# A change to a kernel

A Trainium2 kernel in raw Bass. Each change is traced through the code before it is run; then its result is given, and at the end why.

## The inputs

From the reference program:

~~~python
D_MODEL = 1024
BATCH = 1
SEQ = 256
DEPTH = 2
CHUNK = 128
N_SGU_GROUPS = 8
SGU_WIDTH = D_MODEL
SGU_GROUP = SGU_WIDTH // N_SGU_GROUPS
DIFF_HEAD_DIM = 64
N_DIFF_HEADS = D_MODEL // (2 * DIFF_HEAD_DIM)
DIFF_QK_WIDTH = N_DIFF_HEADS * 2 * DIFF_HEAD_DIM
DIFF_V_WIDTH = N_DIFF_HEADS * 2 * DIFF_HEAD_DIM
Q_BLOCK = 128
ROPE_THETA = 10000.0
N_BRANCH = 2
IN_WIDTH = 2 * SGU_WIDTH + 2 * DIFF_QK_WIDTH + DIFF_V_WIDTH + N_BRANCH * D_MODEL
SPLITS = [SGU_WIDTH, 2 * SGU_WIDTH, 2 * SGU_WIDTH + DIFF_QK_WIDTH,
          2 * SGU_WIDTH + 2 * DIFF_QK_WIDTH,
          2 * SGU_WIDTH + 2 * DIFF_QK_WIDTH + DIFF_V_WIDTH]
D_FF = 2816
ALPHA = (2.0 * DEPTH) ** 0.25
BETA = (8.0 * DEPTH) ** -0.25
LN_EPS = 1e-5
CHUNK_2 = 64
HEAD_DIM = 64
NORM_EPS = 1e-6
D_RWKV = D_MODEL // 2
N_RWKV_HEADS = D_RWKV // HEAD_DIM
D_CONV = D_MODEL // 2
CONV_WIDTH = 31
LORA_DECAY = 64
LORA_ICLR = 64
LORA_GATE = 128
GN_EPS = 1e-5 * HEAD_DIM
CONV_LN_EPS = 1e-5
N_C_LAYERS = DEPTH // 2
def setup_inputs(seed=0):
    out = dict(first_inputs(seed))
    for name, value in second_inputs(seed + 1).items():
        if name != "x":
            out[name + "_2"] = value
    return out
def setup_inputs(seed=0):
    import zlib
    import numpy as np
    out = dict(_drawn_inputs(seed))
    spreads = {}
    factors = {'gate_b': 8.0,
     'sgu_ln_g': 8.0,
     'sgu_ln_b': 8.0,
     'sgu_b': 8.0,
     'diff_ln_g': 8.0,
     'a_lnx_g_2': 4.812,
     'a_lnx_b_2': 3.525,
     'b_ln_g_2': 3.396,
     'b_ln_b_2': 3.613,
     'c_q_norm_g_2': 7.673,
     'c_k_norm_g_2': 8.0}
    for name, (base, spread) in spreads.items():
        noise = np.random.default_rng([zlib.crc32(name.encode()), seed]).standard_normal(out[name].shape)
        drawn = base * np.exp(spread * noise) if base else spread * noise
        out[name] = __import__('jax').numpy.asarray(drawn.astype(out[name].dtype))
    for name, factor in factors.items():
        out[name] = (out[name] * factor).astype(out[name].dtype)
    return out
~~~

## The kernel

This version passes the check below. Parts that the changes do not touch are left out, as marked.

~~~python
import math
from contextlib import ExitStack, contextmanager
import numpy as np
import concourse.bass as bass
import concourse.mybir as mybir
P = 128
T = 256
TB = T // P
D = 1024
KT = D // P
FF = 2816
STEP = 256
STEPS = FF // STEP
DEPTH = 2
HALF = 512
SLOTS = 6
UNIT = 2048
LN_EPS = 1e-5
RMS_EPS = 1e-6
ALPHA = (2.0 * DEPTH) ** 0.25
GROUPS = 8
DHEADS = 8
HD = 64
ROPE_THETA = 10000.0
NEG = -1e30
IN1 = 7168
COL_U, COL_Q, COL_V, COL_G = 0, 2048, 4096, 5120
RH = 8
LORA = 256
RW = 512
# ... lines 31 to 36 stand in the diff
DIFF_GENS = (11, 7)
class Counts:
    def __init__(self, engine, held):
        self.engine, self.held, self.loops = engine, held, []
        self.seen = {n: 1 for n in STARTED}
    def so_far(self, name):
        v = self.seen.get(name, 0)
        for i, per_pass in self.loops:
            if per_pass.get(name, 0):
                v = i * per_pass[name] + v
        return v
    def count(self, name, k=1):
        self.seen[name] = self.seen.get(name, 0) + k
    def next(self, name, k=1):
        self.count(name, k)
        return self.so_far(name)
    def hold(self):
        self.engine.sem_inc(self.held, 1)
    @contextmanager
    def loop(self, n, which):
        per_pass = PER_PASS.get(which, {})
        before = dict(self.seen)
        self.hold()
        with self.engine.Fori(0, n) as i:
            self.loops.append((i, per_pass))
            yield i
            self.loops.pop()
        grew = {k: v - before.get(k, 0) for k, v in self.seen.items() if v != before.get(k, 0)}
        assert grew == per_pass, (which, grew)
        for k, v in grew.items():
            self.seen[k] = before.get(k, 0) + n * v
PER_PASS = {
    "sp ffn": {"lo0": 1, "lo1": 1, "lo2": 1},
    "act ffn": {"ld0": 32, "used0": 1, "ld1": 32, "used1": 1, "ht_tr": 1, "ld2": 16, "used2": 1},
    "dve ffn": {"hi0": 1, "used0": 1, "lo0": 1, "hi1": 1, "used1": 1, "lo1": 1, "h_silu": 2, "ht_hi": 1, "hi2": 1, "used2": 1,
        "lo2": 1},
    "pe ffn": {"lo0": 1, "lo1": 1, "h_ready": 1, "ht_ready": 1, "lo2": 1},
}
USED = ("x", "w_in", "gate_b", "sgu_ln_g", "sgu_ln_b", "sgu_w", "sgu_b", "lam", "diff_ln_g", "w_branch", "w_out",
        "ffn_w1", "ffn_w3", "ffn_w2", "ln_g", "ln_b",
        "norm_gains_2", "ffn_w_gate_2", "ffn_w_up_2", "ffn_w_down_2", "a_w_in_2", "a_shift_mu_2",
        "a_decay_up_2", "a_decay_base_2", "a_iclr_up_2", "a_iclr_base_2", "a_gate_up_2", "a_k_k_2", "a_k_a_2",
        "a_r_k_2", "a_lnx_g_2", "a_lnx_b_2", "b_conv_w_2", "b_conv_b_2", "b_ln_g_2", "b_ln_b_2", "ab_w_out_2",
        "c_w_in_2", "c_forget_bias_2", "c_q_norm_g_2", "c_k_norm_g_2", "c_w_out_2")
def program(nc, a, out):
    f32, f32r, bf16 = mybir.dt.float32, mybir.dt.float32r, mybir.dt.bfloat16
    ACT = mybir.ActivationFunctionType
    ALU = mybir.AluOpType
    X = mybir.AxisListType.X
    ds = bass.ds
    ctx = ExitStack()
    ctx.enter_context(nc.allow_non_contiguous_dma("small parameters"))
# ... lines 89 to 94 left out
    wh = [sb(f"wh{s}", [P, UNIT], f32r)[:, :] for s in range(4)]
# ... lines 96 to 103 left out
    hTh = [sb("hTh", [P, 2, T], f32r)]
    hTl = [sb("hTl", [P, 2, T], f32r)]
# ... lines 106 to 117 left out
    bank = [ctx.enter_context(nc.psum_tensor(f"bank{i}", [P, HALF], f32)) for i in range(8)]
    def part(at, *shape):
        n = int(np.prod(shape))
# ... lines 121 to 131 left out
    for s, (f_at, h_at, l_at) in enumerate(((4096, 6144, 8192), (0, 10240, 12288)), 4):
        wf.append(part(f_at, UNIT))
        wh.append(over(f"wh{s}", h_at, UNIT)[:, :])
        wl.append(over(f"wl{s}", l_at, UNIT)[:, :])
    hTh.append(over("hTh1", 2048, 2, T))
    hTl.append(over("hTl1", 2560, 2, T))
# ... lines 138 to 166 left out
    negm_wide, identb = negm_f.bitcast(bf16), identb_f.bitcast(bf16)
    negm = negm_wide[:, P:T]
# ... lines 169 to 171 left out
    new("held", "start_ld", "const_ld", "warm", "zeros", "first_hi", "first_lo", "half", "pre_var", "pre_rstd")
# ... lines 173 to 181 left out
    new("sq", "x_new", "done", "head_var", "head_rstd", "c_ld", "sel_ready", "fsq", "fabs", "fln", "cumT_ready", "eT1_tr", "eT1_ready")
# ... lines 183 to 188 left out
    SEM = {n: ctx.enter_context(nc.semaphore(n)) for n in names}
# ... lines 190 to 212 left out
    k_grams = [part(at, 4, 2, P) for at in (0, 1024, 4096, 5120)]
    b_grams = [part(at, 4, P) for at in (10240, 10752, 8192, 8704)]
    w_s = part(13312, TB, RW)
    u_s = part(2048, TB, RW)
    y_rwkv = part(6144, TB, RW)
    y_conv = part(7168, TB, RW)
    y_sq = part(9216, TB, RW)
    yflat = y[:, :, :].rearrange("p b n -> p (b n)")
    def two(t):
        return t.rearrange("p (b n) -> p b n", b=TB)
    lora_q, lora_p, lora_m = (two(yflat[:, j * 512:(j + 1) * 512]) for j in range(3))
    loraT = yflat[:, 1536:2048].rearrange("p (w t) -> p w t", w=2)
    gluT = yflat[:, 0:4 * (CONV - 1 + T)].rearrange("p (c t) -> p c t", c=4)
    conv_g = yflat[:, 1152:1152 + RW]
    lora_up = hid[:, :, :].rearrange("p b n -> p (b n)")
    gate_up = sil[:, :, :].rearrange("p b n -> p (b n)")
    lnx_g, lnx_b = lora_up, gate_up
    k_k, k_a = (nc.alloc_sbuf_tensor_at(f"row{j}", [P, RW], f32, offset=hT_at + 4 * RW * j)[:, :] for j in range(2))
    mu_v, r_k = k_k, k_a
    gflat = gains[:, :, :].rearrange("p a n -> p (a n)")
    pair_t, pair_m = gflat[:, 0:P], gflat[:, P:2 * P]
    merge_m = [pair_m] + [gflat[:, (2 + m) * P:(3 + m) * P] for m in range(6)]
    gram_m = gflat[:, 8 * P:10 * P].rearrange("p (w t) -> p w t", w=2)
    cum_in, cum_ex = gflat[:, 10 * P:11 * P], gflat[:, 11 * P:12 * P]
    tot_m = gflat[:, 12 * P:12 * P + 2]
    h_sum, h_rstd, bonus = (gflat[:, 1544 + 16 * j:1560 + 16 * j] for j in range(3))
    tot_s = gflat[:, 1592:1596]
    state = k_k.rearrange("p (q n) -> p q n", q=4)
    N_t, D_t, DT_t, Z_t = ([wf[s][:, g * HALF:(g + 1) * HALF].rearrange("p (a t) -> p a t", a=4) for g in range(4)]
                           for s in (0, 3, 2, 1))
    rows_T = [nc.alloc_sbuf_tensor_at(f"rows_T{b}", [P, 4, 4, P], f32, offset=xT_at + 4 * KT * T * b) for b in range(TB)]
    ROW_A, ROW_R, ROW_B, ROW_K = range(4)
    start_bank, first_dt, z_bank, fill_bank = (1, 3, 4, 5), (6, 7, 4, 5), (1, 3), (0, 2)
    FILLS = [(kind, 4 * b + n if kind == "key" else 2 * b + n) for b in range(TB) for kind, count in (("beta", 2), ("key", 4))
             for n in range(count)]
    def merge_group(i):
        return 2 * (i // 12) + i % 2
    def merge_level(i):
        return i % 12 // 2 + 1
    def heads(t):
        return t.rearrange("p (h n) -> p h n", n=HD)
    def per_head(t):
        return t.rearrange("p (h a) -> p h a", a=1).broadcast_to([P, RH, HD])
    def both(t):
        return t.rearrange("p (a n) -> p a n", a=1).broadcast_to([P, TB, t.shape[1]])
    def four(t):
        return t.rearrange("p (a n) -> p a n", a=1).broadcast_to([P, 4, P])
    fqkT = part(0, 2, 8, T)
    fval = part(4096, TB, D)
    fgate = part(6144, TB, D)
    fsq_k = [fgate[:, b, HALF:D] for b in range(TB)]
    sel = part(12288, FOX, P)
# ... lines 265 to 271 stand in the diff
    fabs = hid.rearrange("p b n -> p (b n)")[0:FOX, 0:T]
# ... lines 273 to 279 stand in the diff
        c = Counts(sp, SEM["held"])
        def load(s, *pieces):
            sp.wait_ge(SEM[f"lo{s}"], c.so_far(f"lo{s}"))
            c.count(f"lo{s}")
            for dst, src in pieces:
                sp.dma_start(dst, src).then_inc(SEM[f"ld{s}"], 16)
        def rows(w):
            return w.rearrange("(k p) n -> p k n", p=P)
        def up_unit(w1, w3, j, s, h):
            dst = wf[s].rearrange("p (k n) -> p k n", k=4)
            load(s, *((dst[:, :, m * STEP:(m + 1) * STEP],
                       rows(w)[:, 4 * h:4 * h + 4, ds(j * STEP, STEP)]) for m, w in enumerate((w1, w3))))
        def up(w1, w3, j, s):
            for h in range(2):
                up_unit(w1, w3, j, s + h, h)
        def down(w2, j, s=2):
            load(s, (wf[s].rearrange("p (k n) -> p k n", k=2), rows(w2[ds(j * STEP, STEP), :])))
        def half_panel(w, col, s, h):
            load(s, (wf[s].rearrange("p (k n) -> p k n", k=4), rows(w)[:, 4 * h:4 * h + 4, ds(col, HALF)]))
        def panel(w, col, pair):
            for h in range(2):
                half_panel(w, col, 2 * pair + h, h)
        def ffn(w1, w3, w2, led=False, next_led=False, first=False):
            if not led:
                up(w1, w3, 0, 4)
            if not next_led:
                up(w1, w3, 1, 0)
            down(w2, 0)
            if first:
                constants_in()
            down(w2, STEPS - 1, 3)
            with c.loop(STEPS - 2, "sp ffn") as j:
                up(w1, w3, j + 2, 0)
                down(w2, j + 1)
        def constants_in():
            for dst, src in ((mhalf[:, :], a["c_mhalf"]), (cs, a["c_rope"]), (tri, a["c_tri"]), (laminit, a["c_laminit"]),
                             (negm_f, a["c_negm"]), (identb_f, a["c_identb"])):
                sp.dma_start(dst, src).then_inc(SEM["const_ld"], 16)
        sp.dma_start(ident[:, :], a["c_ident"]).then_inc(SEM["start_ld"], 16)
        sp.dma_start(x[:, :, :], a["x"][0].rearrange("(b p) n -> p b n", p=P)).then_inc(SEM["start_ld"], 16)
        for n in STARTED:
            sp.sem_inc(SEM[n], 1)
        for l in range(DEPTH):
            w1, w3, w2 = (a[n][l] for n in ("ffn_w1", "ffn_w3", "ffn_w2"))
            w_in, w_br, w_out = (a[n][l] for n in ("w_in", "w_branch", "w_out"))
            ffn(w1[0], w3[0], w2[0], first=l == 0)
            for n, pair in enumerate((2, 0, 1, 0, 1, 0, 1, 0, 1, 0, 1, 0, 1)):
                panel(w_in, n * HALF, pair)
            panel(w_br[0], 0, 0)
            panel(w_in, 13 * HALF, 1)
            panel(w_br[0], HALF, 1)
            for p in range(2):
# ... lines 332 to 364 left out
        load(4, (wf[4][:, 0:KT * FOX].rearrange("p (k n) -> p k n", k=KT), rows(wc)[:, :, 4 * D:4 * D + FOX]))
        for col, pair in ((HALF, 0), (D + HALF, 1), (2 * D + HALF, 0), (3 * D, 0), (3 * D + HALF, 1)):
            panel(wc, col, pair)
# ... lines 368 to 376 left out
    def _(pool):
# ... lines 378 to 425 left out
        copy = pool.tensor_copy
# ... lines 427 to 450 left out
        def shift(dst, src, got):
            pool.wait_ge(SEM["q_ready"], c.next("q_ready"))
            pool.dma_start(dst[1:P, :, :], src[0:P - 1, :, :]).then_inc(SEM[got], 16)
            pool.dma_start(dst[0:1, 1, :], src[P - 1:P, 0, :]).then_inc(SEM[got], 16)
        shift(lora_p, lora_q, "prev0_ld")
        for dst, src in ((gate_up, a["a_gate_up_2"][0]), (k_a, bcast_row(a["a_k_a_2"], RW)),
                         (iclr_base, bcast_row(a["a_iclr_base_2"], RW))):
            pool.dma_start(dst, src).then_inc(SEM["ab_ld"], 16)
        shift(kp, kq, "prev1_ld")
        for dst, src in ((convw_rows[0:31, :], a["b_conv_w_2"][0]), (convw_rows[31:32, :], a["b_conv_b_2"]),
                         (mu_r, bcast_row(mu[0:1, 0:RW], RW))):
            pool.dma_start(dst, src).then_inc(SEM["ab_ld"], 16)
        pool.wait_ge(SEM["kk_ready"], c.next("kk_ready"))
        pool.dma_start(mu_v, bcast_row(mu[0:1, 2 * RW:3 * RW], RW)).then_inc(SEM["late_ld"], 16)
        power(h_rstd, h_sum, 16, "head_var", "head_rstd")
        pool.wait_ge(SEM["k_new"], c.next("k_new"))
        pool.wait_ge(SEM["g_ready"], c.next("g_ready", TB))
        for dst, src in ((r_k, bcast_row(a["a_r_k_2"].rearrange("o h n -> o (h n)"), RW)),
                         (conv_g, bcast_row(a["b_ln_g_2"], RW)), (conv_b, bcast_row(a["b_ln_b_2"], RW)),
                         (lnx_g, bcast_row(a["a_lnx_g_2"], RW)), (lnx_b, bcast_row(a["a_lnx_b_2"], RW))):
            pool.dma_start(dst, src).then_inc(SEM["late_ld"], 16)
        shift(kp, kq, "prev0_ld")
        def product(dst, s0, s1, op=ALU.mult):
            pool.tensor_tensor(dst, s0, s1, op).then_inc(SEM["made"], 1)
            pool.wait_ge(SEM["made"], c.next("made"))
        shift(kp, kq, "prev1_ld")
        pool.wait_ge(SEM["late_ld"], c.next("late_ld", 16 * 6))
        pool.wait_ge(SEM["rk_ready"], c.next("rk_ready"))
        product(r_t, r_t, k_new)
        pool.tensor_tensor(r_t, r_t, both(r_k), ALU.mult).then_inc(SEM["rk_made"], 1)
        pool.wait_ge(SEM["bonus_done"], c.next("bonus_done"))
        for b in range(TB):
            product(heads(r_t[:, b, :]), heads(rv_t[:, b, :]), per_head(bonus[:, 8 * b:8 * b + 8]))
        product(r_t, r_t, both(lnx_b), ALU.add)
        product(r_t, r_t, g_t)
        pool.tensor_tensor(g_t, g_t, both(lnx_g), ALU.mult).then_inc(SEM["post_made"], 1)
        power(h_rstd[:, 0:8], h_sum[:, 0:8], 8, "head_var", "head_rstd")
        for b in range(TB):
            norm(b)
        power(h_rstd[:, 8:16], h_sum[:, 8:16], 8, "head_var", "head_rstd")
        pool.wait_ge(SEM["ya_ready"], c.next("ya_ready", TB))
        two_norms(0, 3, 0, 4)
        two_norms(0, 5, 1, 0)
        loads = [(fbias, a["c_forget_bias_2"].rearrange("o d -> d o")), (ones_c, a["c_ones"][0:FOX, 0:1])]
        for w, n in enumerate(("c_q_norm_g_2", "c_k_norm_g_2")):
            for m in range(2):
                loads.append((qk_gain[m * HD:(m + 1) * HD, w:w + 1], a[n].rearrange("o d -> d o")))
        for dst, src in loads:
            pool.dma_start(dst, src).then_inc(SEM["c_ld"], 16)
        two_norms(1, 1, 1, 2)
        def head_norms():
# ... lines 502 to 512 stand in the diff
        gains_load(g2[1, 5:6, :], g2[1, 5:6, :])
        for b in range(TB):
            norm(b)
    @block.scalar
    def _(act):
        c = Counts(act, SEM["held"])
        def prep(s, dmas=1):
            act.wait_ge(SEM[f"ld{s}"], c.next(f"ld{s}", 16 * dmas))
            act.wait_ge(SEM[f"used{s}"], c.so_far(f"used{s}"))
            c.count(f"used{s}")
            act.activation(wh[s], wf[s], ACT.Copy).then_inc(SEM[f"hi{s}"], 1)
        def take_x(b, banks=(6, 7)):
            for r in range(2):
                act.wait_ge(SEM["tr"], c.next("tr"))
                act.activation(xTh[:, 4 * r:4 * r + 4, b * P:(b + 1) * P],
                               bank[banks[r]][:, :].rearrange("p (k t) -> p k t", k=4), ACT.Copy).then_inc(SEM["xt_hi"], 1)
        def silu(b, bk):
            act.activation(sil[:, b, :], bank[bk][:, 0:STEP], ACT.Silu).then_inc(SEM["h_silu"], 1)
        def first_up(b, bk):
            act.wait_ge(SEM["up"], c.next("up"))
            silu(b, bk)
        def take_hidden(b, i):
            act.wait_ge(SEM["ht_tr"], c.next("ht_tr"))
            act.activation(hTh[i][:, :, b * P:(b + 1) * P],
                           bank[6][:, :].rearrange("p (k t) -> p k t", k=2)[:, :, b * P:(b + 1) * P], ACT.Copy)\
               .then_inc(SEM["ht_hi"], 1)
        def square_sum(b):
            if b == 0:
                act.wait_ge(SEM["half"], c.next("half"))
            else:
                act.wait_ge(SEM["used3"], c.so_far("used3"))
            for h in range(2):
                act.activation(y[:, b, h * HALF:(h + 1) * HALF], bank[2 * b + h][:, :], ACT.Square,
                               accum_out=ssq[:, 2 * b + h:2 * b + h + 1]).then_inc(SEM["sq"], 1)
        def new_square_sum(b):
            act.wait_ge(SEM["x_new"], c.next("x_new"))
            act.activation(y[:, b, :], x[:, b, :], ACT.Square, accum_out=ssq[:, 2 * b:2 * b + 1]).then_inc(SEM["sq"], 1)
        LN, RMS, LN_RMS = (False, False), (True, True), (False, True)
        def skewed_head(before):
            if before[0]:
                square_sum(1)
            prep(1, 2)
            prep(2)
            if before[1]:
                new_square_sum(1)
            first_up(0, 4)
            take_hidden(0, 1)
            first_up(0, 5)
            take_x(1)
            take_hidden(0, 0)
            act.wait_ge(SEM["used5"], c.so_far("used5"))
# ... lines 564 to 571 left out
        def take_both(i):
            act.wait_ge(SEM["ht_tr"], c.next("ht_tr"))
            act.activation(hTh[i][:, :, :], bank[6][:, :].rearrange("p (k t) -> p k t", k=2), ACT.Copy)               .then_inc(SEM["ht_hi"], 1)
        def first_head():
# ... lines 576 to 581 left out
            act.activation(wh[4][:, 0:half], wf[4][:, 0:half], ACT.Copy).then_inc(SEM["first_hi"], 1)
            act.activation(wh[4][:, half:UNIT], wf[4][:, half:UNIT], ACT.Copy).then_inc(SEM["hi4"], 1)
# ... lines 584 to 599 left out
        def ffn(before, after):
# ... lines 601 to 605 left out
            with c.loop(STEPS - 3, "act ffn"):
# ... lines 607 to 612 left out
                act.activation(hTh[0][:, :, :], bank[6][:, :].rearrange("p (k t) -> p k t", k=2), ACT.Copy)\
# ... lines 614 to 659 left out
        def preps(pair):
            prep(2 * pair)
            prep(2 * pair + 1)
# ... lines 663 to 868 left out
        def norm_in(s, at, half, squares=fsq):
# ... lines 870 to 876 left out
        def take_heads(w, half, banks=(6, 7)):
            for b in range(TB):
                act.wait_ge(SEM["rope_tr"], c.next("rope_tr"))
                act.activation(fqkT[:, w, 4 * half:4 * half + 4, b * P:(b + 1) * P],
# ... lines 881 to 907 left out
        act.activation(wh[4][:, 0:KT * FOX], wf[4][:, 0:KT * FOX], ACT.Copy).then_inc(SEM["hi4"], 1)
# ... lines 909 to 965 left out
    def _(dve):
        c = Counts(dve, SEM["held"])
        def low(s):
# ... lines 969 to 971 left out
            dve.tensor_tensor(wl[s], wf[s], wh[s].bitcast(f32), ALU.subtract).then_inc(SEM[f"lo{s}"], 1)
        def lows(pair):
            low(2 * pair)
            low(2 * pair + 1)
        def settle(ins):
            ins.then_inc(SEM["dve"], 1)
            dve.wait_ge(SEM["dve"], c.next("dve"))
# ... lines 979 to 987 left out
        def take_hidden(b, i):
            dve.wait_ge(SEM["ht_hi"], c.next("ht_hi"))
            at = slice(b * P, (b + 1) * P)
            dve.tensor_tensor(hTl[i][:, :, at], bank[6][:, :].rearrange("p (k t) -> p k t", k=2)[:, :, at],
                              hTh[i][:, :, at].bitcast(f32), ALU.subtract).then_inc(SEM["ht_ready"], 1)
# ... lines 993 to 997 left out
        def moments(src, b):
            for h in range(2):
                ins = dve.bn_stats(stats[:, h, :], src[:, b, h * HALF:(h + 1) * HALF])
            settle(ins)
            c.hold()
            settle(dve.bn_aggr(mv[:, b, :], stats[:, :, :].rearrange("p a b -> p (a b)")))
            dve.tensor_scalar(ve[:, b:b + 1], mv[:, b, 1:2], LN_EPS, None, ALU.add).then_inc(SEM["var"], 1)
        def normalise(dst, src, gb, b, to):
            settle(dve.scalar_tensor_tensor(src[:, b, :], src[:, b, :], mv[:, b, 0:1], gb[:, 0, :], ALU.subtract, ALU.mult))
# ... lines 1007 to 1020 left out
        class LayerNorm:
            def __init__(self, then_rms=False):
                self.then_rms, self.last, self.to_rms = then_rms, False, then_rms
            def variance(self, b):
# ... lines 1025 to 1028 left out
                settle(ins)
# ... lines 1030 to 1039 left out
        class RmsNorm:
            def __init__(self, factor, last=False):
                self.factor, self.last, self.to_rms = factor, last, not last
            def variance(self, b):
# ... lines 1044 to 1046 left out
                settle(dve.tensor_tensor(ssq[:, 2 * b:2 * b + 1], ssq[:, 2 * b:2 * b + 1], ssq[:, 2 * b + 1:2 * b + 2], ALU.add))
                dve.tensor_scalar(ve[:, b:b + 1], ssq[:, 2 * b:2 * b + 1], 1.0 / (D * self.factor ** 2),
                                  RMS_EPS / self.factor ** 2, ALU.mult, ALU.add).then_inc(SEM["var"], 1)
            def scaled(self, b):
# ... lines 1051 to 1056 left out
                settle(ins)
# ... lines 1058 to 1064 left out
        def take_both(i):
            dve.wait_ge(SEM["ht_hi"], c.next("ht_hi"))
            dve.tensor_tensor(hTl[i][:, :, :], bank[6][:, :].rearrange("p (k t) -> p k t", k=2),
                              hTh[i][:, :, :].bitcast(f32), ALU.subtract).then_inc(SEM["ht_ready"], 1)
        def first_head(half):
# ... lines 1070 to 1072 left out
            dve.tensor_tensor(wl[4][:, 0:cols], wf[4][:, 0:cols], wh[4][:, 0:cols].bitcast(f32), ALU.subtract)\
# ... lines 1074 to 1077 left out
            dve.tensor_tensor(wl[4][:, cols:UNIT], wf[4][:, cols:UNIT], wh[4][:, cols:UNIT].bitcast(f32), ALU.subtract)\
# ... lines 1079 to 1117 left out
        def ffn(before, after, half, first=False):
# ... lines 1119 to 1123 left out
            with c.loop(STEPS - 3, "dve ffn"):
# ... lines 1125 to 1130 left out
                dve.tensor_tensor(hTl[0][:, :, :], bank[6][:, :].rearrange("p (k t) -> p k t", k=2),
                                  hTh[0][:, :, :].bitcast(f32), ALU.subtract).then_inc(SEM["ht_ready"], 1)
# ... lines 1133 to 1164 left out
        dve.memset(sil[:, 0, 0:P], 0.0).then_inc(SEM["zeros"], 1)
        for l in range(DEPTH):
# ... lines 1167 to 1186 left out
            settle(dve.tensor_tensor(lam4[:, :, 0, :], lam4[:, :, 0, :], lam4[:, :, 1, :], ALU.mult))
            dve.tensor_reduce(lam_c[:, 0:2], lam4[:, :, 0, :], X, ALU.add).then_inc(SEM["lam_s"], 1)
            for n in range(4):
                p, at = n % 2, 1 - n % 2
                dve.wait_ge(SEM[f"used{2 * at + 1}"], c.so_far(f"used{2 * at + 1}"))
                for b in range(TB):
                    src = bank[2 * b + at][:, :].rearrange("p (h m d) -> p h m d", m=2, d=HD // 2)
                    r2 = rope2.rearrange("p (h m d) -> p h m d", m=2, d=HD // 2)
                    cos = cs[:, 0:1, b, :].broadcast_to([P, 8, HD])
# ... lines 1196 to 1198 left out
                    for m in range(2):
                        ins = dve.tensor_tensor(r2[:, :, m, :], src[:, :, 1 - m, :],
                                                sin[:, :, m, :].broadcast_to([P, 8, HD // 2]), ALU.mult)
# ... lines 1202 to 1204 left out
                    else:
                        settle(ins)
# ... lines 1207 to 1210 left out
            settle(dve.tensor_tensor(lam_c[:, 2:3], lam_c[:, 1:2], lam_c[:, 0:1], ALU.subtract))
            settle(dve.tensor_tensor(lam_c[:, 2:3], lam_c[:, 2:3], laminit[:, l, 0:1], ALU.subtract))
            for r in range(2):
                dve.wait_ge(SEM["sgw_tr"], c.next("sgw_tr"))
                dve.tensor_tensor(sgu_wT[:, 4 * r:4 * r + 4, :], bank[4 + r][:, :].rearrange("p (g t) -> p g t", g=4),
                                  tri[:, :].rearrange("p (a t) -> p a t", a=1).broadcast_to([P, 4, P]), ALU.mult)\
# ... lines 1217 to 1237 left out
            def combine():
                dve.wait_ge(SEM["e_ready"], c.next("e_ready", 4))
                settle(dve.reciprocal(att[:, 8:12], att[:, 4:8]))
                settle(dve.tensor_scalar(att[:, 9:12:2], att[:, 9:12:2], lam_c[:, 2:3], None, ALU.mult))
                dve.tensor_scalar(e_t[:, 1, 0:P], e_t[:, 1, 0:P], att[:, 9:10], None, ALU.mult)
                settle(dve.tensor_scalar(e_t[:, 1, P:P + T], e_t[:, 1, P:P + T], att[:, 11:12], None, ALU.mult))
# ... lines 1244 to 1272 left out
            settle(dve.tensor_scalar(orstd, orstd, laminit[:, l, 1:2], None, ALU.mult))
            dve.wait_ge(SEM["o_out"], c.next("o_out", 8))
            yh = y[:, :, :].rearrange("p b (h e) -> p (b h) e", e=P)
            def heads_out(b):
                hs = slice(8 * b, 8 * b + 8)
                settle(dve.tensor_tensor(yh[:, hs, :], yh[:, hs, :],
                                         orstd[:, hs].rearrange("p (h a) -> p h a", a=1).broadcast_to([P, 8, P]), ALU.mult))
                dve.tensor_tensor(yh[:, hs, :], yh[:, hs, :], dgain.rearrange("p (a e) -> p a e", a=1).broadcast_to([P, 8, P]),
                                  ALU.mult).then_inc(SEM["hb_ready"], 1)
            def gate_out(br, p, b):
# ... lines 1283 to 1291 left out
                else:
                    settle(ins)
# ... lines 1294 to 1336 left out
        def unmixed(dst, mu, at, s=None):
# ... lines 1338 to 1355 left out
        settle(mixed_in(k_new, kp, "prev1_ld"))
# ... lines 1357 to 1360 left out
        settle(dve.tensor_reduce(h_sum, kq.rearrange("p b (h n) -> p (b h) n", n=HD), X, ALU.add))
# ... lines 1362 to 1372 left out
        settle(dve.tensor_tensor(kk_h, kk_h, h_rstd.rearrange("p (h a) -> p h a", a=1).broadcast_to([P, 16, HD]), ALU.mult))
# ... lines 1374 to 1384 left out
        settle(dve.scalar_tensor_tensor(kq, beta, -1.0, both(k_a), ALU.add, ALU.mult))
# ... lines 1386 to 1390 left out
        settle(dve.scalar_tensor_tensor(beta, beta, -1.0, kappa, ALU.mult, ALU.mult))
# ... lines 1392 to 1397 left out
        settle(mixed_in(r_t, kp, "prev0_ld"))
# ... lines 1399 to 1431 left out
        def take_gram(f):
# ... lines 1433 to 1435 left out
            if kind == "key":
                dve.tensor_tensor(k_grams[n // 2][:, 2 * (n % 2):2 * (n % 2) + 2, :, :],
                                  o.rearrange("p (a w t) -> p a w t", a=2, w=2),
                                  gram_m.rearrange("p (a w) t -> p a w t", a=1).broadcast_to([P, 2, 2, P]), ALU.mult)\
# ... lines 1440 to 1443 left out
        def centred(b):
            dve.wait_ge(SEM["y_mm"], c.next("y_mm"))
            s, o = h_sum[:, 8 * b:8 * b + 8], bank[2 + b][:, :]
            settle(dve.tensor_reduce(s, heads(o), X, ALU.add))
            settle(dve.tensor_scalar(s, s, -1.0 / HD, None, ALU.mult))
            dve.tensor_tensor(heads(y_rwkv[:, b, :]), heads(o), per_head(s), ALU.add).then_inc(SEM["yc_ready"], 1)
        def first_state():
# ... lines 1451 to 1454 left out
            for o in range(2):
                f = slice(o * HD, (o + 1) * HD)
                ins = dve.scalar_tensor_tensor(state[f, :, f], bank[0][f, 0:256].rearrange("p (q n) -> p q n", q=4),
                                               1.0 / small_scale, tot_s[f, :].rearrange("p (q a) -> p q a", a=1).broadcast_to([HD, 4, HD]),
# ... lines 1459 to 1489 left out
        def spread(b):
            dve.wait_ge(SEM["yc_sq"], c.next("yc_sq"))
            s = h_sum[:, 8 * b:8 * b + 8]
            settle(dve.tensor_reduce(s, heads(y_sq[:, b, :]), X, ALU.add))
            dve.tensor_scalar(s, s, 1.0 / HD, GN_EPS, ALU.mult, ALU.add).then_inc(SEM["head_var"], 1)
        def gated_y(b):
            t = y_rwkv[:, b, :]
            dve.wait_ge(SEM["head_rstd"], c.next("head_rstd"))
            settle(dve.tensor_tensor(heads(t), heads(t), per_head(h_rstd[:, 8 * b:8 * b + 8]), ALU.mult))
            settle(dve.tensor_tensor(t, t, g_t[:, b, :], ALU.mult))
            dve.tensor_tensor(t, t, r_t[:, b, :], ALU.add).then_inc(SEM["ya_ready"], 1)
        def conv_stats(b):
            settle(dve.bn_stats(stats[:, 0, :], bank[6 + b][:, :]))
            c.hold()
            settle(dve.bn_aggr(mv[:, b, :], stats[:, 0, :]))
            dve.tensor_scalar(ve[:, b:b + 1], mv[:, b, 1:2], LN_EPS, None, ALU.add).then_inc(SEM["var"], 1)
            settle(dve.scalar_tensor_tensor(y_conv[:, b, :], bank[6 + b][:, :], mv[:, b, 0:1], conv_g, ALU.subtract, ALU.mult))
# ... lines 1507 to 1540 left out
        def head_squares(squares=fsq):
            for b in range(TB):
                dve.wait_ge(SEM["fsq"], c.next("fsq"))
                settle(dve.tensor_reduce(fss[:, b, :], squares[b].rearrange("p (h d) -> p h d", d=HD), X, ALU.add))
                dve.tensor_scalar(fss[:, b, :], fss[:, b, :], 1.0 / HD, RMS_EPS, ALU.mult, ALU.add).then_inc(SEM["head_var"], 1)
        def scale_heads(half):
            for b in range(TB):
                dve.wait_ge(SEM["head_rstd"], c.next("head_rstd"))
                t = y[:, b, half * HALF:(half + 1) * HALF].rearrange("p (h d) -> p h d", d=HD)
                dve.tensor_tensor(t, t, frs[:, b, :].rearrange("p (h a) -> p h a", a=1).broadcast_to([P, 8, HD]), ALU.mult)\
                   .then_inc(SEM["rope"], 1)
        def norm_heads(half):
            head_squares()
            scale_heads(half)
        def half_x(b, r, bk):
            dve.wait_ge(SEM["xt_hi"], c.next("xt_hi"))
            at = slice(4 * r, 4 * r + 4), slice(b * P, (b + 1) * P)
            dve.tensor_tensor(xTl[:, at[0], at[1]], bank[bk][:, :].rearrange("p (k t) -> p k t", k=4),
                              xTh[:, at[0], at[1]].bitcast(f32), ALU.subtract).then_inc(SEM["xt_ready"], 1)
        def maxima(h):
            q = h % 2
            dve.wait_ge(SEM[f"s_ready{q}"], c.next(f"s_ready{q}"))
            for j in range(4):
                at = slice(0, P) if j < 2 else slice(P, P + T)
                ins = dve.tensor_reduce(fatt[q][:, j:j + 1], bank[score_banks[q][j % 2]][:, at], X, ALU.max, negate=True)
            ins.then_inc(SEM["smax"], 1)
        def inverses(h):
            dve.wait_ge(SEM["e_ready"], c.next("e_ready", 4))
            settle(dve.reciprocal(fatt[h % 2][:, 8:12], fatt[h % 2][:, 4:8]))
        def take_turned():
            dve.wait_ge(SEM["eT1_tr"], c.next("eT1_tr"))
            dve.tensor_copy(feT[:, 1, :, :], bank[7][:, 0:384].rearrange("p (k t) -> p k t", k=3)).then_inc(SEM["eT1_ready"], 1)
        def take_output(h):
            dve.wait_ge(SEM["o_ready"], c.next("o_ready"))
            dve.tensor_tensor(y[:, :, h * P:(h + 1) * P].rearrange("p b (m e) -> p b m e", m=2),
                              bank[6][:, 0:T].rearrange("p (b m e) -> p b m e", b=TB, m=2),
                              fatt[h % 2][:, 8:12].rearrange("p (b m a) -> p b m a", b=TB, a=1).broadcast_to([P, TB, 2, HD]),
                              ALU.mult).then_inc(SEM["o_out"], 1)
            c.count("o_out")
        def gate_outputs(half):
            dve.wait_ge(SEM["gen0"], c.next("gen0"))
            dve.wait_ge(SEM["o_out"], c.so_far("o_out"))
            at = slice(half * HALF, (half + 1) * HALF)
            for b in range(TB):
                dve.tensor_tensor(y[:, b, at], y[:, b, at], fgate[:, b, at], ALU.mult).then_inc(SEM["hb_ready"], 1)
        head_squares()
        c.count("gen1")
        dve.wait_ge(SEM["hi4"], c.next("hi4"))
        c.count("used4")
        at = slice(0, KT * FOX)
        dve.tensor_tensor(wl[4][:, at], wf[4][:, at], wh[4][:, at].bitcast(f32), ALU.subtract).then_inc(SEM["lo4"], 1)
        scale_heads(0)
        head_squares(fsq_k)
        scale_heads(1)
        c.count("gen0")
        dve.wait_ge(SEM["c_ld"], c.next("c_ld", 16 * 7))
        settle(dve.tensor_scalar(qk_gain[:, 0:1], qk_gain[:, 0:1], HD ** -0.5, None, ALU.mult))
        dve.wait_ge(SEM["used4"], c.so_far("used4"))
        dve.tensor_scalar(flog, bank[1][0:FOX, 0:T], fbias, None, ALU.add).then_inc(SEM["gen1"], 1)
        dve.wait_ge(SEM["gen1"], c.next("gen1"))
        dve.scalar_tensor_tensor(fabs, flog, -1.0, flog, ALU.mult, ALU.max).then_inc(SEM["fabs"], 1)
        lows(0)
# ... lines 1603 to 1608 stand in the diff
        c.count("gen0")
        lows(1)
        maxima(0)
        low(0)
        inverses(0)
        c.count("gen0")
        norm_heads(1)
        maxima(1)
        take_turned()
        low(1)
        inverses(1)
        take_output(0)
        maxima(2)
        take_turned()
        low(2)
        inverses(2)
        take_output(1)
        c.count("gen0")
        norm_heads(1)
        maxima(3)
        take_turned()
        low(3)
        low(0)
        inverses(3)
        take_output(2)
        c.count("gen0")
        maxima(4)
        take_turned()
        low(1)
        inverses(4)
        take_output(3)
        maxima(5)
        take_turned()
        low(0)
        inverses(5)
        take_output(4)
        maxima(6)
        take_turned()
        gate_outputs(0)
        low(1)
        inverses(6)
        take_output(5)
        maxima(7)
        take_turned()
        low(2)
        inverses(7)
        take_output(6)
        half_x(0, 0, 4)
        half_x(1, 0, 5)
        take_turned()
        take_output(7)
        gate_outputs(1)
# ... lines 1661 to 1676 left out
    def _(pe):
# ... lines 1678 to 1682 left out
        def tile(s, k, q, b, o):
            r = slice(q * HALF, (q + 1) * HALF)
            t = slice(b * P, (b + 1) * P)
            return three(o, xTh[:, k, t], xTl[:, k, t], wh[s][:, r], wl[s][:, r], k == 0, k == KT - 1)
        def unit(s, h, b, o, tiles=(0, 1, 2, 3)):
# ... lines 1688 to 1700 left out
        def free(at, taken=True):
# ... lines 1702 to 1706 left out
        def panel(pair, at):
            free(at)
            for h in range(2):
                whole_unit(2 * pair + h, h, outs(at))
# ... lines 1711 to 1726 left out
        def down(s, i, b, ks, first=False, last=False):
            t = slice(b * P, (b + 1) * P)
            for k in ks:
                for n in range(2):
                    r = slice(k * D + n * HALF, k * D + (n + 1) * HALF)
                    ins = three(bank[2 * b + n][:, :], hTh[i][:, k, t], hTl[i][:, k, t], wh[s][:, r], wl[s][:, r],
# ... lines 1733 to 1863 left out
        pe.wait_ge(SEM["zeros"], c.next("zeros"))
        busy(12, 0, sil[:, 0, 0:P])
        pe.wait_ge(SEM["start_ld"], c.next("start_ld", 16 * 2))
        for l in range(DEPTH):
# ... lines 1868 to 1900 left out
            def scores(h):
                q = h % 2
                for at, t, n in ((0, slice(0, P), P), (P, slice(P, T), T)):
# ... lines 1904 to 1907 left out
                    for m in range(2):
                        ins = pe.matmul(o[m][:, n - P:n], identb, negm, start=False, stop=True)
# ... lines 1910 to 2013 left out
        for k in range(KT):
            for b in range(TB):
                t = slice(b * P, (b + 1) * P)
                r = slice(k * 256, (k + 1) * 256)
                ins = three(bank[2 * b][:, 0:256], xTh[:, k, t], xTl[:, k, t], wh[0][:, r], wl[0][:, r], k == 0, k == KT - 1)
# ... lines 2019 to 2027 left out
        for at, m in ((6, cum_in), (4, cum_ex)):
# ... lines 2029 to 2045 left out
        def turn_rows(g, pair, bk):
            for i in range(2):
                q = 2 * (g % 2) + i
                for w, t in enumerate(pair):
# ... lines 2050 to 2196 left out
                ins = pe.transpose(bank[bk][:, q * P:(q + 1) * P], src[:, q * P:(q + 1) * P], ident[:, :])
            ins.then_inc(SEM["tr"], 1)
        def part_unit(s, h, b, bk, start, stop):
            if b == 0:
                pe.wait_ge(SEM[f"lo{s}"], c.next(f"lo{s}"))
            t = slice(b * P, (b + 1) * P)
            for q in range(4):
                k = 4 * h + q
                r = slice(q * HALF, (q + 1) * HALF)
                ins = three(bank[bk][:, :], xTh[:, k, t], xTl[:, k, t], wh[s][:, r], wl[s][:, r], start and q == 0, stop and q == 3)
            if b:
                ins.then_inc(SEM[f"used{s}"], 1)
            return ins
        busy(14, 1, ident[:, :])
        pe.wait_ge(SEM["yb_ready"], c.next("yb_ready"))
        turn_half(y_conv[:, 0, :], 6)
        busy(4, 1, ident[:, :])
        pe.wait_ge(SEM["ya_ready"], c.next("ya_ready"))
        turn_half(y_rwkv[:, 0, :], 4)
        x_in()
        part_unit(1, 1, 0, 0, True, False)
        pe.wait_ge(SEM["yb_ready"], c.next("yb_ready"))
        turn_half(y_conv[:, 1, :], 7)
        part_unit(2, 1, 0, 1, True, False)
        pe.wait_ge(SEM["ya_ready"], c.next("ya_ready"))
        turn_half(y_rwkv[:, 1, :], 5)
        x_in()
        x_in()
        part_unit(0, 0, 0, 0, False, True)
        part_unit(3, 0, 0, 1, False, True).then_inc(SEM["half"], 1)
        part_unit(1, 1, 1, 2, True, False)
        pe.wait_ge(SEM["yc_ready"], c.next("yc_ready", TB))
        part_unit(2, 1, 1, 3, True, False)
        x_in()
        part_unit(0, 0, 1, 2, False, True)
        turn(0, y, "x_ready")
        part_unit(3, 0, 1, 3, False, True)
        ffn(y, "x_ready", y)
        ffn(y, "x_ready", y)
        into_mixer(y)
        def turn_heads(half, banks=(6, 7)):
            for b in range(TB):
                pe.wait_ge(SEM["rope"], c.next("rope"))
                for q in range(4):
                    ins = pe.transpose(bank[banks[b]][:, q * P:(q + 1) * P],
                                       y[:, b, half * HALF + q * P:half * HALF + (q + 1) * P], ident[:, :])
                ins.then_inc(SEM["rope_tr"], 1)
        def heads_in():
            pe.wait_ge(SEM["qk_ready"], c.next("qk_ready", 2))
        def scores(h):
            q = h % 2
            for at, t, n in ((0, slice(0, P), P), (P, slice(P, T), T)):
# ... lines 2249 to 2261 stand in the diff
            pe.wait_ge(SEM["o_out"], c.so_far("o_out"))
            c.count("o_out")
            for m, bk, to in ((1, 7, "eT1_tr"), (0, 6, "a_tr")):
                for j in range(3):
                    ins = pe.transpose(bank[bk][:, j * P:(j + 1) * P], fe_t[:, m, j * P:(j + 1) * P], ident[:, :])
                ins.then_inc(SEM[to], 1)
        def outputs(h):
            pe.wait_ge(SEM["aT_ready"], c.next("aT_ready"))
            pe.wait_ge(SEM["eT1_ready"], c.next("eT1_ready"))
            for b in range(TB):
                for m in range(2):
                    o = bank[6][:, (2 * b + m) * HD:(2 * b + m + 1) * HD]
                    for j in range(b + 1):
                        ins = pe.matmul(o, feT[:, m, b + j, :], fval[:, j, h * P + m * HD:h * P + (m + 1) * HD],
                                        start=(j == 0), stop=(j == b))
            ins.then_inc(SEM["o_ready"], 1)
        def half_turn(b, r, bk):
            pe.wait_ge(SEM["hb_ready"], c.next("hb_ready"))
            for q in range(4):
                k = 4 * r + q
                ins = pe.transpose(bank[bk][:, q * P:(q + 1) * P], y[:, b, k * P:(k + 1) * P], ident[:, :])
            ins.then_inc(SEM["tr"], 1)
        free(1)
        pe.wait_ge(SEM["lo4"], c.next("lo4"))
        for k in range(KT):
            r = slice(k * FOX, (k + 1) * FOX)
            ins = three(bank[1][0:FOX, 0:T], wh[4][:, r], wl[4][:, r], xTh[:, k, :], xTl[:, k, :], k == 0, k == KT - 1)
        ins.then_inc(SEM["used4"], 1)
        free(0)
        whole_unit(2, 0, outs(0))
        turn_heads(0)
        whole_unit(3, 1, outs(0))
        heads_in()
        turn_heads(1)
        pe.wait_ge(SEM["gen1"], c.so_far("gen1"))
        free(0)
        whole_unit(0, 0, outs(0))
        heads_in()
        pe.wait_ge(SEM["cumT_ready"], c.next("cumT_ready"))
        pe.wait_ge(SEM["sel_ready"], c.next("sel_ready"))
        scores(0)
        whole_unit(1, 1, outs(0))
        scores(1)
        turn_pairs()
        free(0)
        whole_unit(2, 0, outs(0))
        outputs(0)
        scores(2)
        turn_pairs()
        turn_heads(1, (1, 3))
        whole_unit(3, 1, outs(0))
# ... lines 2313 to 2330 left out
        outputs(4)
        scores(6)
        turn_pairs()
        free(0)
        whole_unit(2, 0, outs(0))
        outputs(5)
        scores(7)
        turn_pairs()
        whole_unit(3, 1, outs(0))
        outputs(6)
        half_turn(0, 0, 4)
        half_turn(1, 0, 5)
        turn_pairs()
        x_in()
        unit(0, 0, 0, bank[1][:, :])
        outputs(7)
        free(0, False)
        unit(2, 0, 0, bank[0][:, :])
        half_turn(0, 1, 7)
        half_turn(1, 1, 6)
        for _ in range(2):
            x_in()
        unit(1, 1, 0, bank[1][:, :])
        unit(3, 1, 0, bank[0][:, :]).then_inc(SEM["half"], 1)
        x_in()
        unit(0, 0, 1, bank[3][:, :])
        unit(2, 0, 1, bank[2][:, :])
        unit(1, 1, 1, bank[3][:, :])
        turn(0, y, "x_ready")
        unit(3, 1, 1, bank[2][:, :])
        ffn(y, "x_ready", None)
    ctx.close()
def constants():
    f = np.float32
    def bf16(t):
        return (t.astype(f).view(np.uint32) >> 16).astype(np.uint16).view(f)
    pos = np.arange(T, dtype=f)
    inv = (f(ROPE_THETA) ** (-np.arange(0, HD, 2, dtype=f) / f(HD))).astype(f)
    ang = pos[:, None] * inv[None, :]
    cos, sin = np.cos(ang).astype(f), np.sin(ang).astype(f)
    rope = np.stack([np.concatenate([cos, cos], 1), np.concatenate([-sin, sin], 1)])
    r = np.arange(P)
    lam = np.array([0.8 - 0.6 * math.exp(-0.3 * l) for l in range(DEPTH)])
    before, up_to = r[:, None] < r[None, :], r[:, None] <= r[None, :]
    first = r[:, None] < HD
    masks = []
    for m in range(7):
        n = 1 << m
        merged = (r[:, None] // (2 * n) == r[None, :] // (2 * n)) & (r[:, None] // n % 2 == 1) & (r[None, :] // n % 2 == 0)
        masks.append((merged | (r[:, None] == r[None, :])).astype(f))
    masks = [masks[0].T] + masks + [2.0 ** 40 * before, 2.0 ** 40 * up_to, up_to.astype(f) - first, before.astype(f) - first,
# ... lines 2382 to 2388 stand in the diff
        "c_rope": np.ascontiguousarray(rope.reshape(2, TB, P, HD).transpose(2, 0, 1, 3)),
        "c_tri": (r[:, None] <= r[None, :]).astype(f),
        "c_laminit": np.ascontiguousarray(np.broadcast_to(np.stack([lam, 1 - lam], 1).astype(f), (P, DEPTH, 2))),
        "c_negm": bf16(np.concatenate([np.zeros((P, P)), np.where(r[None, :] <= r[:, None], 0, NEG)], 1)),
        "c_identb": bf16(np.eye(P)),
    }
def kernel(**inputs):
    import concourse.bacc as bacc
    from concourse.bass_utils import run_bass_kernel_spmd
    nc = bacc.Bacc("TRN2", target_bir_lowering=False, num_devices=1)
    arrays = {n: np.ascontiguousarray(v) for n, v in inputs.items() if n in USED}
    arrays.update(constants())
    f32 = mybir.dt.float32
    a = {n: nc.dram_tensor(f"in_{n}", v.shape, f32, kind="ExternalInput").ap() for n, v in arrays.items()}
    out = nc.dram_tensor("out", (1, T, D), f32, kind="ExternalOutput").ap()
    program(nc, a, out)
    got = run_bass_kernel_spmd(nc, [{f"in_{n}": v for n, v in arrays.items()}], core_ids=[0])
    return got.results[0]["out"]
~~~

## The check

Each version is built for the chip and then run in the instruction-level simulator with its race detector on. The run must end, and the outputs must be finite and agree with the reference within bounds. A version can fail by a data race, a semaphore race, a deadlock, NaN or inf, wrong values, a read of memory that it has not written, or a refusal by the build. The simulator fills memory that was never written with NaN and refuses most reads of bytes that still belong to an earlier tile.

## Change 1, to the kernel above

~~~diff
--- before.py
+++ after.py
@@ -31,6 +31,7 @@
 CONV = 31
 GN_EPS = 1e-5 * HD
 FOX = 16
+SEL = 48
 DECAY = -math.exp(-0.5)
 STARTED = [f"{n}{s}" for n in ("lo", "used") for s in range(SLOTS)] + [
     "gen0", "gen1", "s_ready0", "s_ready1", "a_ready", "a_tr", "o_out"]
@@ -265,7 +266,8 @@
     fe_t = part(12288, 2, 384)
     feT = part(13056, 2, 3, P)
     fatt = [part(13824 + 16 * q, 16) for q in range(2)]
-    cumh, cuml = hTh[0][0:FOX, 0, :], hTl[0][0:FOX, 0, :]
+    cum = hTh[0][0:SEL, 0, :]
+    cumh, cuml = hTh[0][0:FOX, 0, :], hTh[0][SEL - FOX:SEL, 0, :]
     fbias = part(14368, 1)[0:FOX, :]
     ones_c = part(14400, 1)[0:FOX, :]
     flog = part(14576, T)[0:FOX, :]
@@ -273,7 +275,7 @@
     qk_gain = part(14448, 2)
     fss = part(14832, TB, 8)
     frs = part(14848, TB, 8)
-    selr = wh[5][0:FOX, :].rearrange("p (a t) -> p a t", a=FOX)
+    selr = wh[5][0:SEL, :].rearrange("p (a t) -> p a t", a=FOX)
     fsq = (rope1, rope2)
     @block.sync
     def _(sp):
@@ -502,11 +504,11 @@
             for b in range(TB):
                 power(frs[:, b, :], fss[:, b, :], 8, "head_var", "head_rstd")
         pool.wait_ge(SEM["used5"], c.next("used5", 3))
-        pool.dma_start(sel[0:FOX, :, :], a["c_sel"]).then_inc(SEM["c_ld"], 16)
+        pool.dma_start(sel[0:SEL, :, :], a["c_sel"]).then_inc(SEM["c_ld"], 16)
         head_norms()
         head_norms()
         pool.wait_ge(SEM["c_ld"], c.next("c_ld", 16 * 7))
-        copy(selr, sel[0:FOX, :, :]).then_inc(SEM["sel_ready"], 1)
+        copy(selr, sel[0:SEL, :, :]).then_inc(SEM["sel_ready"], 1)
         head_norms()
         head_norms()
         two_norms(1, 3, 1, 4)
@@ -1603,6 +1605,7 @@
         dve.wait_ge(SEM["fln"], c.next("fln"))
         settle(dve.scalar_tensor_tensor(flog, flog, 0.0, fabs, ALU.min, ALU.subtract))
         settle(dve.tensor_tensor_scan(fabs, ones_c.broadcast_to([FOX, T]), flog, 0.0, ALU.mult, ALU.add))
+        settle(dve.memset(cum.bitcast(f32), 0.0))
         settle(dve.tensor_scalar(cumh, fabs, -1.0, None, ALU.mult))
         dve.scalar_tensor_tensor(cuml, fabs, -1.0, cumh.bitcast(f32), ALU.mult, ALU.subtract)\
            .then_inc(SEM["cumT_ready"], 1)
@@ -2249,13 +2252,12 @@
                 o = [bank[score_banks[q][m]][:, at:at + n] for m in range(2)]
                 for m in range(2):
                     pair = selr[:, 2 * h + m, :]
-                    pe.matmul(o[m], pair, cumh[:, 0:n], start=True, stop=False)
-                    pe.matmul(o[m], pair, cuml[:, 0:n], start=False, stop=False)
+                    pe.matmul(o[m], pair, cum[:, 0:n], start=True, stop=False)
+                for m in range(2):
+                    pe.matmul(o[m][:, n - P:n], identb, negm, start=False, stop=False)
                 for m in range(2):
                     f = slice(m * HD, (m + 1) * HD)
-                    pe.matmul(o[m], fqkT[f, 0, h, t], fqkT[f, 1, h, 0:n], start=False, stop=False)
-                for m in range(2):
-                    ins = pe.matmul(o[m][:, n - P:n], identb, negm, start=False, stop=True)
+                    ins = pe.matmul(o[m], fqkT[f, 0, h, t], fqkT[f, 1, h, 0:n], start=False, stop=True)
             ins.then_inc(SEM[f"s_ready{q}"], 1)
         def turn_pairs():
             pe.wait_ge(SEM["e_ready"], c.next("e_ready", 4))
@@ -2382,7 +2384,8 @@
                                     ~first, first]
     return {
         "c_masks": np.concatenate([np.asarray(m, f) for m in masks], 1),
-        "c_sel": np.broadcast_to(np.eye(FOX, dtype=f)[:, :, None], (FOX, FOX, P)).copy(),
+        "c_sel": np.broadcast_to(np.concatenate([np.eye(FOX, dtype=f), np.zeros((SEL - 2 * FOX, FOX), f), np.eye(FOX, dtype=f)])
+                                 [:, :, None], (SEL, FOX, P)).copy(),
         "c_ones": np.ones((P, P), f),
         "c_ident": np.eye(P, dtype=f),
         "c_mhalf": np.concatenate([np.full((P, P), -0.5, f), np.full((P, 1), HD ** -0.5, f)], 1),
~~~

### Trace

1. The diff, in order.
 - `SEL = 48` is a new constant.
 - `cum` is `hTh[0][0:48, 0, :]`. `cumh` stays on rows 0:16. `cuml` moves from `hTl[0]` rows 0:16 to `hTh[0]` rows 32:48.
 - `selr` takes 48 rows of `wh[5]` instead of 16.
 - The pool DMA of `c_sel` into `sel` and the pool copy into `selr` grow to 48 rows; semaphores `c_ld` and `sel_ready` are unchanged.
 - DVE gains a settled memset of `cum` to 0.0.
 - In `scores`, two selector matmuls per m become one with K=48, the mask matmul moves before the query-key matmul, and the stop flag and `ins` move to the latter.
 - `c_sel` becomes (48, 16, 128).

2. The constant. `np.concatenate([eye(16), zeros((SEL - 2 * FOX, FOX)), eye(16)])` has 16+16+16 = 48 rows and 16 columns. `[:, :, None]` broadcast to (48, 16, 128) is legal. Row i and row 32+i both select head i. For h=0, m=0 `pair` is `selr[:, 0, :]`: rows 0 and 32 are one. For h=7, m=1 the index is 15: rows 15 and 47. The product is cumh[i] + cuml[i], the old sum, provided rows 16:32 are finite. The DRAM tensor takes `v.shape`, so it follows.

3. The selector buffers. `sel = part(12288, FOX, P)` has 2048 columns and all partitions, so `sel[0:48]` is in bounds. Could rows 16:48 still be in use when the DMA lands? The DMA follows `pool.wait_ge(SEM["used5"], c.next("used5", 3))`. The overlapping `wl[5]` at 12288 is a full-partition tile, so the wait that freed rows 0:16 frees the others also. The same holds for `selr` over `wh5` at 10240, whose consumers are the same units. The copy waits for `c_ld` up by 16*7: one `sel` load plus six others (`fbias`, `ones_c`, four gains), which makes seven. All seven must have posted fully for the total, so every row has landed.

4. Later overwriting. `fe_t` (12288) and `feT` (13056) lie over `sel` columns, and `fatt` at 13824 and 13840 does too. Could they be written while the copy still reads rows 16:48? `maxima(0)` waits on `s_ready0`, raised by `scores(0)`, which is behind `pe.wait_ge(SEM["sel_ready"], ...)`. The copy raises `sel_ready` on completion, so the chain covers all 48 rows.

5. The memset of `cum`. Rows 16:48 of `hTh[0]` are new to this phase. Their earlier users include the hidden-state writes on ScalarE, VectorE's reads of them when it makes `hTl`, and the down matmuls, all on full partitions (`hTh[i][:, k, t]`). The old code wrote rows 0:16 of the same tensor at that place, and the DVE waits before it (`gen1`, `fln`, `used4`) come from work after the feed-forward block. The PE semaphores there follow the down matmuls in PE order, and the Trainium skill's TensorE page says matmuls complete in program order. No wait was removed from that place. The memset is inside `settle`, so its `dve` increment and wait match by `c.next("dve")`.

6. Writes after the memset. `settle(tensor_scalar(cumh, ...))` overwrites rows 0:16 after the memset has completed. `cuml` then reads `fabs` and `cumh`, both starting at partition 0, and writes rows 32:48. Is a shifted output partition a hazard? The Trainium skill's VectorE page bases its hang rule and the back end's refusal on inputs starting in different quadrants; here both start in quadrant 0. A changed output quadrant only holds the instruction. Start 32 is a quadrant boundary. `cumT_ready` is raised by this last write, with the memset and `cumh` already settled, so PE sees all 48 rows. Rows 16:32 hold exactly zero.

7. Operand types. `cum` is f32r from `hTh`, written as float32 by the memset through `bitcast(f32)`. Does that break the f32r matmul? Zero has the same bits in both, so values are unaffected. The skill does not say whether a builder demands f32r producers; this remains a small build risk. `cumh` and `cuml` are still written as f32r. `pair` and `cum` have equal K=48 and both start at partition 0, so operands match.

8. `scores`, first pass: at=0, n=128. Per bank: `cum` start=True on columns 0:128, mask on o[:, 0:128], query-key stop=True on 0:128. Second pass: at=128, n=256. `cum` starts on columns 128:384, clearing only bits of the bank; the finished 0:128 data stays, as the PSUM page states. The mask adds on the last 128 of the 256, then query-key adds on all 256 and stops. Every column is overwritten once by the start, and later matmuls find its bit set. Banks for m=0 and m=1 are separate, so the interleaved groups do not clear one another. For masked columns -1e30 arrives before the query-key term; the rounded sum is still about -1e30, so its exponential is zero.

9. Could different row tiles write one bank together? In pass 1 query-key m=1 uses rows 64:128 on bank B; pass 2 then runs `cum` m=0 (rows 0:48, bank A) and `cum` m=1 (rows 0:48, bank B). The second selector matmul must queue behind the first on the same rows. The old list had the mirror image: `cuml` m=1 on low rows to B, query-key m=0, then query-key m=1 on high rows to B. The skill warns that such writes may collide, but starts and ends are in program order and another matmul lies between. A modest doubt stays, none shown to fail.

10. The completion signal. `ins` is now the query-key matmul of m=1 in the second pass, the last issued, so `s_ready{q}` covers both banks. No wait was lost from the start of `scores`. Releasing `hTh[0]` to the last feed-forward block: ScalarE rewrites it after `ht_tr`, a PE increment issued after `scores(7)`.

11. Weighing. Data, sums, counts and order close. The riskiest new access is the PE read of `cum` rows 16:48, closed by `settle(dve.memset(cum.bitcast(f32), 0.0))` and `cumT_ready`. What remains is a possible build objection to the float32 memset feeding an f32r matmul. The forecast is a pass.

Verdict before the run: it passes the check (chance of passing: 80 in 100).

### Result

The version failed with a data race.

~~~text
PsumBankConflict: PSUM bank conflict (core 0): PE WRITE(bank5) and the earlier PE WRITE(bank5) both use PSUM bank 5, partitions 0-31, and nothing orders them: the earlier instruction is PE instruction #9552 and engine PE is only synchronized with PE instructions through #9526. PSUM collision: two Tensor Engine matmuls from different row tiles (stationary operands at SBUF partitions 0 and 64, tiling mode 64x128) write the same PSUM bank quadrant (partitions 0-127 and 0-127) without ordering. The PE array runs different row tiles of one tiling mode concurrently; on trn2 this is NRT error 1004 (PSUM_COLLISION) at 4 or more fp32 columns per matmul and silently wrong sums at 1-2 columns.
Prior Instruction I-12007 :  PE Matmult out=[dt.float32@bank5_set:[[512, 128], [1, 128]]] in=[dt.float32r@hTh_set:[[512, 48], [1, 128]], dt.float32r@wh5_51_set+128:[[2048, 48], [1, 128]]] start_tensor_calc=True stop_tensor_calc=False tile_size=(64, 128) tile_position=(0, 0) 
Current Instruction I-12011 :  PE Matmult out=[dt.float32@bank5_set:[[512, 128], [1, 128]]] in=[dt.float32@arena_set+985088:[[15360, 64], [1, 128]], dt.float32@arena_set+983040:[[15360, 64], [1, 128]]] start_tensor_calc=False stop_tensor_calc=True tile_size=(64, 128) tile_position=(64, 0) 
~~~

## Trying a fix

Both writes to bank5 belong to the first pass of `scores(0)`, m=1. The prior one, I-12007, is the selector matmul: 48 rows, `wh5` offset 128 (`selr[:, 1, :]`), row tile (0, 0). The current one, I-12011, is the query-key matmul on partitions 64:128 (983040 = 64 * 15360), row tile (64, 0). `SEL = 48` set this off: 48 rows give the selector a 64-row tile, the mode of the query-key matmul, while the earlier 16 rows likely had a 32-row tile. The mask matmul between them does not count as ordering. Pass two meets the same clash in reverse order. A repair must take the selector out of 64-row mode. `cuml` must start at a quadrant, so 32 rows cannot hold both halves; 80 rows need the full array and put `cuml` at 64:80.

~~~diff
--- before.py
+++ after.py
@@ -32,5 +32,5 @@
 GN_EPS = 1e-5 * HD
 FOX = 16
-SEL = 48
+SEL = 80
 DECAY = -math.exp(-0.5)
 STARTED = [f"{n}{s}" for n in ("lo", "used") for s in range(SLOTS)] + [
~~~

With K=80 the selector spans all row groups, like the mask matmul, so neither pass has two different 64-row tiles on one bank. `cum`, `selr`, the load, the memset and `c_sel` all follow `SEL`: 16 + 48 + 16 rows. Column space and semaphore counts stay. New risks are how the tools tile 80 rows and whether the added rows 48:80 of the buffers are free; the buffers' earlier users covered all partitions. A pass is likely. Chance of passing: 88 in 100.

The patched version passed the check.

The run confirms that `SEL = 80` ends the reported conflict and that the wider buffers pass; the patched version was not run on a chip. It cures the fault by making the selector full height, and keeps the single selector matmul and the new order. Leaving 64-row mode was one repair, not the only one: a PE wait on the completion of the earlier write before the later one would also order the pair. The reverse order named before the run holds for the query-key matmul of m=1 in pass one against the selector matmul of m=1 in pass two; inside pass two the selector comes first, as in pass one. It gives up the selector's chance to share the array with another row tile. That earlier users of the added rows covered all partitions rests partly on left-out lines.

## Why change 1 failed

The PSUM page decides the case: different row tiles of one tiling mode must not write the same bank and quadrant at once, and software has to keep them apart. Before the change, each score bank met only one row tile of the 64-row mode in `scores`: m=0 at position 0, m=1 at 64. Unordered overlap harms a chip, by that page. Whether these writes overlap with full-height mask matmuls between them stays open.

The trace in hindsight. Step 9 asked the right question and dropped it. It tested only the pair across passes, query-key m=1 followed by the next `cum` matmul. The reported pair lies inside one pass, with both mask matmuls and the query-key matmul of m=0 between.

It then called the old order a "mirror image", without working out tile heights. The printed `SEL = 48` and `HD = 64` put both matmuls at a 64-row tile, and the PSUM page gives as its measured case different row tiles of one tiling mode.

Its closing ground, that starts and ends are in program order and another matmul lies between, is not ordering against this collision: the TensorE page shows row tiles running concurrently about 4 ns apart. Step 11 then said that order closes, which was false, and left a build objection to the memset as the only open risk; the failing run got past the build. Step 7's check of K looked only at whether both operands matched. The patched version keeps that memset, now over more rows, and passes.

To carry over. When a matmul's contraction height or start partition changes, work out its row-tile size and position, and check every other matmul that writes the same PSUM bank and quadrant, with no wait on completion between the two, for a different row tile of that same tiling mode. Program order on TensorE does not answer this check.
